# Reordering the warm-up matmuls and the first small-projection matmuls in the opening phase

A Trainium2 kernel in Tile, reviewed for correctness before it was run.

## The reference

~~~python
import math
import jax, jax.numpy as jnp
from jax import lax
import numpy as np
D_MODEL = 1024
BATCH = 1
SEQ = 512
DEPTH = 1
N_META = 16
BLOCK_Q = 128
RMS_EPS = 1e-6
MLA_HEADS = 16
MLA_Q_RANK = 256
MLA_KV_RANK = 128
MLA_NOPE_DIM = 64
MLA_ROPE_DIM = 32
MLA_V_DIM = 64
MLA_WIDTH = MLA_HEADS * MLA_V_DIM
MLA_SCALE = 1.0 / math.sqrt(MLA_NOPE_DIM + MLA_ROPE_DIM)
ROPE_THETA = 10000.0
FOX_HEADS = 16
FOX_HEAD_DIM = 64
FOX_WIDTH = FOX_HEADS * FOX_HEAD_DIM
FOX_SCALE = 1.0 / math.sqrt(FOX_HEAD_DIM)
IN_SPLITS = (MLA_Q_RANK, MLA_KV_RANK, MLA_ROPE_DIM, MLA_WIDTH,
             FOX_WIDTH, FOX_WIDTH, FOX_WIDTH, FOX_HEADS, FOX_WIDTH,
             D_MODEL, D_MODEL)
IN_WIDTH = sum(IN_SPLITS)
kernel_name = 'hybrid_mla_fox_gated_merge'
def rmsnorm(x, g):
    xf = x.astype(jnp.float32)
    y = xf * lax.rsqrt(jnp.mean(xf * xf, axis=-1, keepdims=True) + RMS_EPS)
    return (y * g.astype(jnp.float32)).astype(x.dtype)
def rope(x, pos):
    half = x.shape[-1] // 2
    inv_freq = ROPE_THETA ** (-jnp.arange(half, dtype=jnp.float32) / half)
    ang = pos.astype(jnp.float32)[:, None] * inv_freq[None, :]
    cos, sin = jnp.cos(ang), jnp.sin(ang)
    x1 = x[..., :half].astype(jnp.float32)
    x2 = x[..., half:].astype(jnp.float32)
    return jnp.concatenate([x1 * cos - x2 * sin, x1 * sin + x2 * cos], axis=-1).astype(x.dtype)
def causal_block_attention(q, k, v, scale, cum=None):
    B, H, L, _ = q.shape
    n_real = L - N_META
    nb = n_real // BLOCK_Q
    key_pos = jnp.arange(L)
    def attend(qb, qpos, cq=None):
        s = jnp.einsum('bhqd,bhkd->bhqk', qb, k, preferred_element_type=jnp.float32) * scale
        if cq is not None:
            s = s + (cq[..., :, None] - cum[:, :, None, :])
        s = jnp.where(key_pos[None, :] <= qpos[:, None], s, -jnp.inf)
        p = jax.nn.softmax(s, axis=-1)
        return jnp.einsum('bhqk,bhkd->bhqd', p.astype(v.dtype), v)
    out_meta = attend(q[:, :, :N_META], key_pos[:N_META],
                      None if cum is None else cum[:, :, :N_META])
    def to_blocks(a):
        a = a[:, :, N_META:]
        a = a.reshape((B, H, nb, BLOCK_Q) + a.shape[3:])
        return jnp.moveaxis(a, 2, 0)
    xs = (to_blocks(q), key_pos[N_META:].reshape(nb, BLOCK_Q))
    if cum is not None:
        xs = xs + (to_blocks(cum),)
    out_real = lax.map(lambda args: attend(*args), xs)
    out_real = jnp.moveaxis(out_real, 0, 2).reshape(B, H, n_real, v.shape[-1])
    return jnp.concatenate([out_meta, out_real], axis=2)
def setup_inputs(seed: int = 0) -> dict:
    key = jax.random.key(seed)
    ks = jax.random.split(key, 13)
    f32 = jnp.float32
    def gain(k, n):
        return 1.0 + 0.1 * jax.random.normal(k, (DEPTH, n), f32)
    def dense(k, fan_in, fan_out):
        return jax.random.normal(k, (DEPTH, fan_in, fan_out), f32) * fan_in ** -0.5
    return {
        'x': jax.random.normal(ks[0], (BATCH, SEQ, D_MODEL), f32),
        'meta_tokens': jax.random.normal(ks[1], (N_META, D_MODEL), f32),
        'pre_norm_g': gain(ks[2], D_MODEL),
        'w_in': dense(ks[3], D_MODEL, IN_WIDTH),
        'fox_forget_b': jax.random.uniform(ks[4], (DEPTH, FOX_HEADS), f32, 1.0, 4.0),
        'mla_q_norm_g': gain(ks[5], MLA_Q_RANK),
        'mla_kv_norm_g': gain(ks[6], MLA_KV_RANK),
        'w_uq': dense(ks[7], MLA_Q_RANK, MLA_HEADS * (MLA_NOPE_DIM + MLA_ROPE_DIM)),
        'w_ukv': dense(ks[8], MLA_KV_RANK, MLA_HEADS * (MLA_NOPE_DIM + MLA_V_DIM)),
        'w_br_mla': dense(ks[9], MLA_WIDTH, D_MODEL),
        'w_br_fox': dense(ks[10], FOX_WIDTH, D_MODEL),
        'w_out': dense(ks[11], D_MODEL, D_MODEL),
        'post_norm_g': gain(ks[12], D_MODEL),
    }
def reference(x, meta_tokens, pre_norm_g, w_in, fox_forget_b, mla_q_norm_g, mla_kv_norm_g,
              w_uq, w_ukv, w_br_mla, w_br_fox, w_out, post_norm_g):
    B, S, D = x.shape
    L = S + N_META
    pos = jnp.arange(L)
    h = jnp.concatenate([jnp.broadcast_to(meta_tokens[None].astype(x.dtype), (B, N_META, D)), x], axis=1)
    split_idx = np.cumsum(IN_SPLITS)[:-1].tolist()
    def fox_heads(t):
        return t.reshape(B, L, FOX_HEADS, FOX_HEAD_DIM).transpose(0, 2, 1, 3)
    for l in range(DEPTH):
        u = rmsnorm(h, pre_norm_g[l])
        proj = u @ w_in[l]
        (cq, ckv, k_pe_raw, z_mla, fq, fk, fv, f_logit, z_fox, gate_a, gate_b) = jnp.split(proj, split_idx, axis=-1)
        q = (rmsnorm(cq, mla_q_norm_g[l]) @ w_uq[l]).reshape(B, L, MLA_HEADS, MLA_NOPE_DIM + MLA_ROPE_DIM).transpose(0, 2, 1, 3)
        kv = (rmsnorm(ckv, mla_kv_norm_g[l]) @ w_ukv[l]).reshape(B, L, MLA_HEADS, MLA_NOPE_DIM + MLA_V_DIM).transpose(0, 2, 1, 3)
        q_nope, q_pe = q[..., :MLA_NOPE_DIM], q[..., MLA_NOPE_DIM:]
        k_nope, v_mla = kv[..., :MLA_NOPE_DIM], kv[..., MLA_NOPE_DIM:]
        k_pe = rope(k_pe_raw, pos)[:, None]
        q_m = jnp.concatenate([q_nope, rope(q_pe, pos)], axis=-1)
        k_m = jnp.concatenate([k_nope, jnp.broadcast_to(k_pe, (B, MLA_HEADS, L, MLA_ROPE_DIM))], axis=-1)
        o_mla = causal_block_attention(q_m, k_m, v_mla, MLA_SCALE)
        o_mla = o_mla.transpose(0, 2, 1, 3).reshape(B, L, MLA_WIDTH)
        y_mla = (o_mla * jax.nn.silu(z_mla)) @ w_br_mla[l]
        log_f = jax.nn.log_sigmoid((f_logit + fox_forget_b[l]).astype(jnp.float32)).transpose(0, 2, 1)
        cum = jnp.cumsum(log_f, axis=-1)
        o_fox = causal_block_attention(fox_heads(fq), fox_heads(fk), fox_heads(fv), FOX_SCALE, cum)
        o_fox = o_fox.transpose(0, 2, 1, 3).reshape(B, L, FOX_WIDTH)
        y_fox = (o_fox * jax.nn.silu(z_fox)) @ w_br_fox[l]
        mixed = (jax.nn.sigmoid(gate_a) * y_mla + jax.nn.sigmoid(gate_b) * y_fox) @ w_out[l]
        h = h + rmsnorm(mixed, post_norm_g[l])
    return h[:, N_META:]
_drawn_inputs = setup_inputs
def setup_inputs(seed=0):
    import zlib
    import numpy as np
    out = dict(_drawn_inputs(seed))
    spreads = {}
    factors = {}
    for name, (base, spread) in spreads.items():
        noise = np.random.default_rng([zlib.crc32(name.encode()), seed]).standard_normal(out[name].shape)
        drawn = base * np.exp(spread * noise) if base else spread * noise
        out[name] = __import__('jax').numpy.asarray(drawn.astype(out[name].dtype))
    for name, factor in factors.items():
        out[name] = (out[name] * factor).astype(out[name].dtype)
    return out
~~~

## The kernel before

This version passed the check below.

Parts that the change does not touch are left out, as marked.

~~~python
import math
from contextlib import ExitStack, nullcontext
import numpy as np
import concourse.bass as bass
import concourse.tile as tile
from concourse import mybir
from concourse.masks import make_identity
from concourse._compat import with_exitstack
F32 = mybir.dt.float32
F32R = mybir.dt.float32r
F16 = mybir.dt.float16
BF16 = mybir.dt.bfloat16
I32 = mybir.dt.int32
AF = mybir.ActivationFunctionType
ALU = mybir.AluOpType
AX = mybir.AxisListType
PSUM = bass.MemoryType.PSUM
DRAM = bass.MemoryType.DRAM
D = 1024
S = 512
META = 16
L = S + META
NH = 16
KD = D // 128
EPS = 1e-6
R_Q = 256
R_KV = 128
NOPE = 64
ROPE = 32
HD = 64
THETA = 10000.0
O_CQ, O_ZM, O_FQ, O_FK, O_FV, O_F, O_ZF, O_GA, O_GB = 0, 416, 1440, 2464, 3488, 4512, 4528, 5552, 6576
NSM = R_Q + R_KV + ROPE + NH
SC_MLA = 1.0 / math.sqrt(NOPE + ROPE)
SC_FOX = 1.0 / math.sqrt(HD)
NEG = -1.0e30
PSCALE = 512.0
GRP = ((0, 1, 2), (3,))
SF_STEP = 272
PN_STEP = 5
HALF = 272
ROW = 64
# ... lines 43 to 45 left out
def block_kernel(ctx: ExitStack, tc: tile.TileContext, x, meta_tokens, pre_norm_g, w_in, fox_forget_b,
# ... lines 47 to 56 left out
    const = ctx.enter_context(tc.tile_pool(name="const", bufs=1))
    dram = ctx.enter_context(tc.tile_pool(name="dram", bufs=1, space=DRAM))
    ident = const.tile([128, 128], F32, tag="ident", name="ident")
    make_identity(nc, ident)
    eps_t = const.tile([128, 32], F32, tag="eps", name="eps_t")
    nc.gpsimd.memset(eps_t[:, 0:1], EPS)
    nc.gpsimd.memset(eps_t[:, 1:2], 4.0 * EPS)
    uT0 = [const.tile([128, KD, ROW + L - META], F32R, tag=n, name=n) for n in ("uTh", "uTl")]
    uTh, uTl = (t[:, :, ROW - META :] for t in uT0)
    padp = ctx.enter_context(tc.tile_pool(name="padp", bufs=1, side="right"))
    pad = padp.tile([128, 56], F32, tag="pad", name="pad")
    c_dram = dram.tile([2, NH, L], F32, tag="cdram", name="c_dram")
    qpe_dram = dram.tile([NH, 2, 2, 16, S], F32, tag="qpedram", name="qpe_dram")
    wp = ctx.enter_context(tc.tile_pool(name="wp", bufs=3))
# ... lines 71 to 85 left out
    def wload(srcs):
        uid[0] += 1
        u = uid[0]
        raw = wp.tile([128, 1024], F32, tag="wraw", name=f"wraw{u}")
# ... lines 90 to 102 left out
    def wsplit(ld):
        u, raw, parts, n = ld
        wh, wl = (wp.tile([128, 1024], F32R, tag=t, name=f"{t}{u}") for t in ("wh", "wl"))
# ... lines 106 to 130 left out
    thp = ctx.enter_context(tc.tile_pool(name="thp", bufs=5, side="right"))
    cctx = ExitStack()
    cqk = cctx.enter_context(tc.tile_pool(name="cqk", bufs=1))
    cTh = cqk.tile([128, 3, L], F32R, tag="cTh", name="cTh")
    cTl = cqk.tile([128, 3, L], F32R, tag="cTl", name="cTl")
    accp = ctx.enter_context(tc.tile_pool(name="accp", bufs=3, space=PSUM))
    def acc(name):
        return accp.tile([128, 512], F32, tag="acc", name=name)
# ... lines 139 to 167 left out
    REAL = [slice(META, L)]
    ALLT = [slice(0, HALF), slice(HALF, L)]
# ... lines 170 to 181 left out
    hlp = fctx.enter_context(tc.tile_pool(name="hlp", bufs=2))
    fx = fctx.enter_context(tc.tile_pool(name="fx", bufs=1))
    CT = fx.tile([128, L], F32R, tag="CT", name="CT")
    ONE = fx.tile([128, 128], F32R, tag="ONE", name="ONE")
    KP = [fx.tile([128, L], F32R, tag=n, name=n) for n in ("KPH", "KPL")]
    nc.vector.memset(f32(CT), 0.0)
    nc.vector.memset(f32(ONE), 0.0)
    for h in range(2):
        nc.vector.memset(f32(ONE[64 * h : 64 * h + 2, :]), 1.0)
    hls = {}
    def hl_done(key, n, w):
        def done(i, ps):
            if i == 0:
                hls[key] = hlp.tile([128, 2, n], F32R, tag=f"hl{key[0]}", name="hl" + "".join(map(str, key)))
            hl = hls[key]
            o = w * i
            w_ = min(w, n - o)
            with tc.high_priority(offset=30):
                halved[key, i] = nc.scalar.copy(hl[:, 0, o : o + w_], ps).ins
                lowered[key, i] = split_lo(nc.vector, hl[:, 1, o : o + w_], ps, hl[:, 0, o : o + w_]).ins
        return done
    def q_fox(pr):
        return unit(f"fq{pr}", win_w(O_FQ, pr), u_act, KD, REAL, hl_done(("q", 1, pr), S, S))
    def k_fox(pr):
        halves = hl_done(("k", 1, pr), L, HALF)
        def done(i, ps):
            halves(i, ps)
            if pr and i:
                for h in range(2):
                    with tc.issue_after(first_t[0]) if pr == 1 else nullcontext():
                        dma(f32(CT[64 * h : 64 * h + 2, :]), c_dram[:, 2 * pr + h, :])
        return unit(f"fk{pr}", win_w(O_FK, pr), u_act, KD, ALLT, done)
    lctx = ExitStack()
    with ExitStack() as ph:
        pa = ph.enter_context(tc.tile_pool(name="pa", bufs=2))
        pa1 = ph.enter_context(tc.tile_pool(name="pa1", bufs=1))
        pal = lctx.enter_context(tc.tile_pool(name="pal", bufs=1, side="right"))
        ppt = ph.enter_context(tc.tile_pool(name="ppt", bufs=2, space=PSUM))
        pps = ph.enter_context(tc.tile_pool(name="pps", bufs=2, space=PSUM, side="right"))
        warm = pa1.tile([1, 16], F32, tag="warm", name="warm")
        pin = tc.keep_in_program_order
        hts = {}
        halves = (slice(0, 512), slice(512, D))
        def load_h(t):
            pool, tag = (wp, "wraw") if t < 3 else (pa, "ht")
            hts[t] = pool.tile([128, D], F32, tag=tag, name=f"ht{t}")
            if t == 0:
                nc.sync.dma_start(hts[t][:, halves[0]], x2[0:128, halves[0]])
                pin(nc.scalar.dma_start(hts[t][:, halves[1]], x2[0:128, halves[1]]))
            elif t < 4:
                nc.sync.dma_start(hts[t], x2[128 * t : 128 * t + 128])
            else:
                nc.sync.dma_start(hts[t][0:META], meta_tokens)
        load_h(0)
        pin(nc.scalar.activation(warm[:, 0:1], eps_t[0:1, 0:1], AF.Sqrt))
        wf = pa1.tile([128, KD, NH], F32, tag="wf", name="wf")
        nc.gpsimd.dma_start(wf, win[:, :, O_F : O_F + NH])
        nc.gpsimd.memset(f32(KP[1]), 0.0)
        g8 = pa1.tile([KD, 128], F32, tag="g8", name="g8")
        nc.sync.dma_start(g8, pre_norm_g[0].rearrange("(k p) -> k p", p=128))
        gcol = pa1.tile([128, KD], F32, tag="gcol", name="gcol")
        load_h(1)
        wsh = pa1.tile([128, KD, NSM], F32R, tag="wsh", name="wsh")
        wsl = pa1.tile([128, KD, NSM], F32R, tag="wsl", name="wsl")
        wsr = []
        nsm0 = NSM - NH
        for c in range(4):
            r = pa.tile([128, 2, nsm0], F32, tag="wsr", name=f"wsr{c}", bufs=4)
            nc.sync.dma_start(r, win[:, 2 * c : 2 * c + 2, 0:nsm0])
            wsr.append(r)
        def small_hi(c, copy):
            return copy(wsh[:, 2 * c : 2 * c + 2, 0:nsm0], wsr[c])
        def small_lo(c, eng):
            cs = slice(2 * c, 2 * c + 2)
            return eng.tensor_tensor(out=wsl[:, cs, 0:nsm0], in0=wsr[c], in1=f32(wsh[:, cs, 0:nsm0]), op=ALU.subtract)
        for t in (2, 4, 3):
            load_h(t)
        gq = pa1.tile([128, R_Q + R_KV], F32, tag="gq", name="gq")
        nc.sync.dma_start(gq[:, 0:R_Q], mla_q_norm_g[0:1].broadcast_to([128, R_Q]))
        nc.sync.dma_start(gq[:, R_Q:], mla_kv_norm_g[0:1].broadcast_to([128, R_KV]))
        rt = pa1.tile([128, 5, 4, 16], F32, tag="rt", name="rt")
        nc.sync.dma_start(rt, rope_tok)
        fb = pa1.tile([NH, 1], F32, tag="fb", name="fb")
        nc.sync.dma_start(fb, fox_forget_b.rearrange("a h -> h a"))
        fa = pal.tile([NH, 3, L], F32, tag="fa", name="fa")
        nc.gpsimd.memset(fa[:, 2], 0.0)
        fT = pal.tile([NH, L], F32, tag="fT", name="fT")
        def rstd(dst, ss, n, epsc, rows, pin=lambda ins: ins):
            pin(nc.scalar.activation(dst, ss, AF.Sqrt, bias=eps_t[:rows, epsc : epsc + 1], scale=1.0 / n))
            pin(nc.vector.reciprocal(dst, dst))
        hns, sts, pts0, squared = {}, {}, {}, {}
        def squares(t, pin):
            rows = 128 if t < 4 else META
            ht = hts[t]
            hn = hns[t] = pa.tile([128, D], F32, tag="hn", name=f"hn{t}", bufs=3)
            st1 = sts[t] = pa.tile([128, 16], F32, tag="st1", name=f"st1_{t}")
            if t == 0:
                pin(nc.scalar.activation(hn[:, halves[0]], ht[:, halves[0]], AF.Square, accum_out=st1[:, 2:3]))
                pin(nc.vector.tensor_tensor_reduce(out=hn[:, halves[1]], in0=ht[:, halves[1]], in1=ht[:, halves[1]], scale=1.0,
                                                   scalar=0.0, op0=ALU.mult, op1=ALU.add, accum_out=st1[:, 3:4]))
                pin(nc.vector.tensor_scalar(out=st1[:, 0:1], in0=st1[:, 2:3], scalar1=1.0 / D, scalar2=EPS, op0=ALU.mult,
                                            op1=ALU.add))
                pin(nc.scalar.activation(st1[:, 1:2], st1[:, 3:4], AF.Sqrt, bias=st1[:, 0:1], scale=1.0 / D))
                pin(nc.vector.reciprocal(st1[:, 1:2], st1[:, 1:2]))
            else:
                pin(nc.scalar.activation(hn[:rows], ht[:rows], AF.Square, accum_out=st1[:rows, 0:1]))
                rstd(st1[:rows, 1:2], st1[:rows, 0:1], D, 0, rows, pin)
        def scaled(t, pin):
            rows = 128 if t < 4 else META
            for sl in halves if t == 0 else [slice(0, D)]:
                pin(nc.vector.tensor_scalar(out=hns[t][:rows, sl], in0=hts[t][:rows, sl], scalar1=sts[t][:rows, 1:2],
                                            scalar2=None, op0=ALU.mult))
        def turn(t):
            rows = 128 if t < 4 else META
            for half in range(2):
                pt = acc(f"pt{t}_{half}").rearrange("p (a b) -> p a b", a=4) if t in (1, 4) else \
                    ppt.tile([128, 4, 128], F32, tag="pt", name=f"pt{t}_{half}")
                pts0[t, half] = pt
                for kk in range(4):
                    k = 4 * half + kk
                    tps(pt[:, kk, :rows], hns[t][:rows, 128 * k : 128 * k + 128], ident[:rows, :rows])
        def turned(t, lo, ks, pin):
            rows, d0 = (128, META + 128 * t) if t < 4 else (META, 0)
            for k in ks:
                src = pts0[t, k // 4][:, k % 4, :rows]
                hi, gk = uTh[:, k, d0 : d0 + rows], gcol[:, k : k + 1]
                if lo:
                    pin(nc.vector.scalar_tensor_tensor(out=uTl[:, k, d0 : d0 + rows], in0=src, scalar=gk, in1=f32(hi),
                                                       op0=ALU.mult, op1=ALU.subtract))
                else:
                    pin(nc.scalar.activation(hi, src, AF.Copy, scale=gk))
        def turned_all(t):
            rows, d0 = (128, META + 128 * t) if t < 4 else (META, 0)
            for half in range(2):
                um = pa.tile([128, 4, 16], F32, tag="um", name=f"um{t}_{half}")
                ks, ts = slice(4 * half, 4 * half + 4), slice(d0, d0 + rows)
                nc.vector.tensor_tensor(out=um, in0=pts0[t, half][:, :, :rows], op=ALU.mult,
                                        in1=gcol[:, ks].unsqueeze(2).broadcast_to([128, 4, rows]))
                nc.scalar.copy(uTh[:, ks, ts], um)
                split_lo(nc.vector, uTl[:, ks, ts], um, uTh[:, ks, ts])
        psms = {}
        def small(t, which, ks=range(KD)):
            d0, q0 = (META + 128 * t, 0) if t < 4 else (0, R_Q)
            if t not in psms:
                psms[t] = acc("psm4")[:, 0:NSM] if t == 4 else pps.tile([128, NSM], F32, tag="psm", name=f"psm{t}")
            ts = slice(d0, d0 + 128)
            for k in ks:
                for q, (u, w) in enumerate(((uTh, wsh), (uTl, wsh), (uTh, wsl))):
                    if q in which:
                        mm(psms[t][:, q0:], u[:, k, ts], w[:, k, q0:], start=(k == 0 and q == 0),
                           stop=(k == KD - 1 and q == 2))
        def back(t):
            rows, d0, q0 = (128, META + 128 * t, 0) if t < 4 else (META, 0, R_Q)
            psm = psms[t]
            sm = pa.tile([128, NSM], F32, tag="sm", name=f"sm{t}")
            st2 = pa.tile([128, 16], F32, tag="st2", name=f"st2_{t}")
            k0 = R_Q + R_KV
            both = [(a, b, i) for a, b, i in ((0, R_Q, 0), (R_Q, k0, 1)) if a >= q0]
            for a, b, i in both:
                squared[t] = nc.scalar.activation(sm[:rows, a:b], psm[:rows, a:b], AF.Square, scale=(b - a) ** -0.5,
                                                  accum_out=st2[:rows, i : i + 1]).ins
            tm = pa.tile([128, 2, 2, 16], F32, tag="tm", name=f"tm{t}")
            for i in range(2):
                for cs in range(2):
                    nc.vector.tensor_tensor(out=tm[:rows, i, cs], in0=psm[:rows, k0 + 16 * i : k0 + 16 * i + 16],
                                            in1=rt[:rows, t, 2 * i + cs], op=ALU.mult)
            nc.vector.tensor_tensor(out=sm[:rows, k0 : k0 + 32].rearrange("p (a b) -> p a b", a=2), in0=tm[:rows, 0],
                                    in1=tm[:rows, 1], op=ALU.add)
            rstd(st2[:rows, 2 + both[0][2] : 4], st2[:rows, both[0][2] : 2], 1, 0, rows)
            nc.scalar.copy(sm[:rows, k0 + 32 :], psm[:rows, k0 + 32 :])
            for a, b, i in both:
                nc.vector.scalar_tensor_tensor(out=sm[:rows, a:b], in0=psm[:rows, a:b], scalar=st2[:rows, 2 + i : 3 + i],
                                               in1=gq[:rows, a:b], op0=ALU.mult, op1=ALU.mult)
            return sm
        def latent(t, sm):
            rows, d0, q0 = (128, META + 128 * t, 0) if t < 4 else (META, 0, R_Q)
            k0 = R_Q + R_KV
            pc = pps.tile([128, 4, 128], F32, tag="pc", name=f"pc{t}", bufs=1)
            i0 = q0 // 128
            for i in range(i0, 3):
                tps(pc[:, i, :rows], sm[:rows, 128 * i : 128 * i + 128], ident[:rows, :rows])
            tps(pc[0 : ROPE + NH, 3, :rows], sm[:rows, k0:NSM], ident[:rows, :rows])
            ds = slice(d0, d0 + rows)
            with tc.high_priority(offset=60):
                nc.scalar.copy(cTh[:, i0:3, ds], pc[:, i0:3, :rows])
                nc.scalar.copy(KP[0][0:ROPE, ds], pc[0:ROPE, 3, :rows])
                nc.scalar.activation(fT[:, ds], pc[ROPE : ROPE + NH, 3, :rows], AF.Identity, bias=fb)
                split_lo(nc.vector, cTl[:, i0:3, ds], pc[:, i0:3, :rows], cTh[:, i0:3, ds])
                split_lo(nc.vector, KP[1][0:ROPE, ds], pc[0:ROPE, 3, :rows], KP[0][0:ROPE, ds])
        order = tc.manual_schedule(engines={mybir.EngineType.PE})
        ph.enter_context(order)
        free = lambda ins: ins
        spun = acc("spun")
        for _ in range(8):
            mm(spun, ONE, CT[:, 0:512], start=True, stop=True)
        gps = ppt.tile([128, 4, 128], F32, tag="pt", name="gps")
        tps(gps[:, 0, 0:KD], g8, ident[0:KD, 0:KD])
        squares(0, pin)
        scaled(0, pin)
        pin(nc.vector.tensor_copy(gcol, gps[:, 0, 0:KD]))
        turn(0)
        for _ in range(4):
            mm(spun, ONE, CT[:, 0:512], start=True, stop=True)
        squares(1, pin)
        scaled(1, pin)
        pin(nc.gpsimd.tensor_copy(wsh[:, :, nsm0:], wf))
        for c in range(4):
            pin(small_hi(c, nc.gpsimd.tensor_copy))
        turn(1)
        turned(0, 0, range(KD), pin)
        turned(0, 1, range(KD), pin)
        pin(nc.gpsimd.tensor_tensor(out=wsl[:, :, nsm0:], in0=wf, in1=f32(wsh[:, :, nsm0:]), op=ALU.subtract))
        for c in (0, 1):
            pin(small_lo(c, nc.gpsimd))
        turned(1, 0, range(KD), pin)
        turned(1, 1, range(KD), pin)
        small(0, (0, 1))
        small(1, (0, 1))
        for c in (2, 3):
            pin(small_lo(c, nc.vector))
        squares(2, pin)
        scaled(2, pin)
        squares(4, pin)
        scaled(4, pin)
        squares(3, pin)
        scaled(3, pin)
        small(0, (2,))
        sms = {0: back(0)}
        turn(2)
        turn(4)
        small(1, (2,))
        turned_all(4)
        turned(2, 0, range(KD), free)
        turned(2, 1, range(KD), free)
        sms[1] = back(1)
        three, first_half, second_half = (0, 1, 2), range(KD // 2), range(KD // 2, KD)
        small(4, three)
        sms[4] = back(4)
        latent(0, sms[0])
        turn(3)
        turned(3, 0, range(KD), free)
        turned(3, 1, range(KD), free)
        small(2, three, first_half)
        latent(1, sms[1])
        small(2, three, second_half)
        sms[2] = back(2)
        small(3, three, first_half)
        latent(4, sms[4])
        small(3, three, second_half)
        sms[3] = back(3)
        latent(2, sms[2])
        qk = q_fox(0) + k_fox(0)
        behind[:] = [squared[1]]
        run(qk[:7])
        latent(3, sms[3])
        nc.scalar.activation(fa[:, 0], fT, AF.Abs)
        nc.scalar.activation(fa[:, 0], fa[:, 0], AF.Exp, scale=-1.0)
        nc.scalar.activation(fa[:, 0], fa[:, 0], AF.Ln, bias=1.0)
        nc.vector.scalar_tensor_tensor(out=fa[:, 1], in0=fT, scalar=0.0, in1=fa[:, 0], op0=ALU.min, op1=ALU.subtract)
        run(qk[7:])
        with tc.issue_after(lowered[("k", 1, 0), 1]):
            nc.vector.tensor_tensor_scan(out=fa[:, 0], data0=fa[:, 1], data1=fa[:, 2], initial=0.0, op0=ALU.add,
                                         op1=ALU.add)
        ch = pal.tile([NH, 2, L], F32R, tag="ch", name="ch")
        with tc.issue_after(halved[("k", 1, 0), 1]):
            nc.scalar.activation(ch[:, 0], fa[:, 0], AF.Copy, scale=-1.0 / SC_FOX)
            nc.scalar.activation(pad[0:1, 0:1], eps_t[0:1, 0:1], AF.Exp)
        nc.vector.scalar_tensor_tensor(out=ch[:, 1], in0=fa[:, 0], scalar=-1.0 / SC_FOX, in1=f32(ch[:, 0]),
                                       op0=ALU.mult, op1=ALU.subtract)
        for i in range(2):
            for h in range(2):
                nc.sync.dma_start(f32(CT[64 * h + i : 64 * h + i + 1, :]), f32(ch[h : h + 1, i]))
        for i in range(2):
            sums_out.append(nc.sync.dma_start(c_dram[i], f32(ch[:, i])).ins)
    gctx = ctx.enter_context(ExitStack())
    PAIRED = [i + 4 * j for i in range(4) for j in range(2)]
    gates = [(i, 1) for i in range(KD)] + [(i, 0) for i in PAIRED]
    def gate_unit():
        i, br = gates.pop(0)
        def done(_, ps):
            ths[i, br] = thp.tile([128, S], F32, tag="th", name=f"th{i}{br}")
            nc.scalar.activation(ths[i, br], ps, AF.Tanh, scale=0.5)
        return unit(f"pg{i}{br}", win_w((O_GA, O_GB)[br], i), u_act, KD, REAL, done)
    with ExitStack() as att:
        att.enter_context(tc.manual_schedule(engines={mybir.EngineType.PE}))
        ac = att.enter_context(tc.tile_pool(name="ac", bufs=1))
        aw = att.enter_context(tc.tile_pool(name="aw", bufs=2))
        stp = att.enter_context(tc.tile_pool(name="stp", bufs=4, space=PSUM))
        ovp = att.enter_context(tc.tile_pool(name="ovp", bufs=1, space=PSUM))
        QP = ac.tile([128, S], F32R, tag="QP", name="QP")
        maskt = ac.tile([128, L + 16], BF16, tag="maskt", name="maskt")
        nc.gpsimd.memset(maskt, 0.0)
        nc.gpsimd.affine_select(out=maskt[:, 400:L], in_=maskt[:, 400:L], pattern=[[-1, 128]], base=0,
                                channel_multiplier=1, compare_op=ALU.is_ge, fill=NEG)
        pn = [ac.tile([128, 2, n, 128], F16, tag=f"pn{g}", name=f"pn{g}") for g, n in enumerate((17, 9))]
        pts = [ac.tile([128, 9, 512], F16, tag=f"pt{h}", name=f"pt{h}") for h in range(2)]
        vh = ac.tile([128, 9, 128], F16, tag="vh", name="vh")
        vps = [ac.tile([128, 9, 128], F16, tag=f"vp{s}", name=f"vp{s}") for s in range(2)]
        nc.gpsimd.memset(vh[:, 0], 0.0)
        for b in range(4):
            nc.gpsimd.memset(pn[b // 3][:, :, PN_STEP * b % 15, :], 0.0)
        gT = []
        wuqh = wuq.rearrange("p k (h e) -> p k h e", e=NOPE + ROPE)
        def load_qp(pr):
            dma(f32(QP), qpe_dram[2 * pr : 2 * pr + 2].rearrange("h i x f s -> (h i x f) s"))
        def q_mla(pr):
            ld = []
            def load():
                if not ld:
                    ld.append(wload([wuq[:, :, 192 * pr : 192 * pr + 192], wukv[:, 256 * pr : 256 * pr + 256]]))
            def get():
                load()
                u, raw, _, _ = ld[0]
                wh, wl = (wp.tile([128, 1024], F32R, tag=t, name=f"{t}{u}") for t in ("wh", "wl"))
                cuts = [(raw[:, 0:384].rearrange("p (b e) -> p b e", e=96)[:, :, 0:NOPE], lambda t: t[:, 0:256].rearrange("p (b e) -> p b e", e=NOPE)),
                        (raw[:, 384:640].rearrange("p (h a e) -> p a h e", h=2, a=2), lambda t: t[:, 256:512].rearrange("p (a h e) -> p a h e", a=2, h=2))]
                for src, to in cuts:
                    with tc.issue_after(behind[0]) if behind else nullcontext():
                        nc.scalar.copy(to(wh), src)
                for src, to in cuts:
                    split_lo(nc.gpsimd, to(wl), src, to(wh))
                w = mw[pr] = [(wh[:, o : o + 128], wl[:, o : o + 128]) for o in range(0, 512, 128)]
                return (lambda k: w[k][0]), (lambda k: w[k][1])
            get.load = load
            halves = hl_done(("q", 0, pr), S, S)
            def q_done(i, ps):
                halves(i, ps)
                if pr:
                    load_qp(pr)
            return unit(f"mq{pr}", get, cq_act, 2, REAL, q_done)
        def pe_unit(g):
            def room():
                if g == 0:
                    return [p.rearrange("p a b -> p (a b)")[:, 0 : 8 * S].bitcast(F32).rearrange("p (c s) -> p c s", c=4)
                            for p in pts]
                return gT[0][:, 4:8], gT[1][:, 4:8]
            def results(x):
                if g == 0:
                    return gT[x][:, 4:6]
                return room()[x][:, 2:4]
            if g == 0:
                nc.sync.dma_start(room()[0][:, 0:2], rope_pe)
            out = []
            w = {}
            def half(xi, ws=None):
                if ws:
                    w[0] = ws
                return (lambda k: w[0][2 * xi + k][0]), (lambda k: w[0][2 * xi + k][1])
            def srcs():
                if g:
                    tc.keep_in_program_order(nc.sync.dma_start(room()[0][:, 0:2], rope_pe))
                return [wuqh[:, k, 8 * g : 8 * g + 8, NOPE + 16 * x : NOPE + 16 * x + 16]
                        for x in range(2) for k in range(2)]
            for xi in range(2):
                get = (lambda: half(1)) if xi else weights(srcs, lambda ws: half(0, ws))
                def done(i, ps, xi=xi):
                    r0, tt = room()
                    for cs in range(2):
                        nc.vector.tensor_tensor(out=tt[:, 2 * xi + cs], in0=ps, in1=r0[:, cs], op=ALU.mult)
                out += unit(f"ppe{g}{xi}", get, cq_act, 2, REAL, done)
            def rest(x):
                tt, rr = room()[1], results(x)
                nc.gpsimd.tensor_tensor(out=tt[:, x], in0=tt[:, x], in1=tt[:, 3 - x], op=(ALU.subtract, ALU.add)[x])
                hi, lo = rr[:, 0], rr[:, 1]
                nc.gpsimd.tensor_copy(hi.bitcast(F32R), tt[:, x])
                split_lo(nc.gpsimd, lo.bitcast(F32R), tt[:, x], hi)
                if g:
                    store(x, 0, 8)
                else:
                    for h in range(2):
                        for i in range(2):
                            r = 64 * h + 32 * i + 16 * x
                            dma(f32(QP[r : r + 16]), rr[16 * h : 16 * h + 16, i])
            def store(x, a, b):
                for i in range(2):
                    dma(qpe_dram[8 * g + a : 8 * g + b, i, x], results(x)[16 * a : 16 * b, i])
            return out, rest, store
        mw = {}
        def k_mla(pr):
            return unit(f"mk{pr}", lambda: by_k(mw[pr][2], 1), ckv_act, 1, ALLT, hl_done(("k", 0, pr), L, HALF))
        vsc = {}
        def v_unit(br, pr):
            st = {}
            if br == 0:
                get = lambda: by_k(mw[pr][3], 1)
                nk, act = 1, ckv_act
            else:
                get, nk, act = win_w(O_FV, pr), KD, u_act
            def done(i, ps):
                if i == 0:
                    st["sc"] = aw.tile([128, 16], F32, tag="vsc", name=f"vsc{br}{pr}", bufs=4)
                    st["ps"] = ps
                sc = st["sc"]
                nc.vector.tensor_reduce(out=sc[:, i : i + 1], in_=ps, op=ALU.max, axis=AX.X, apply_absolute_value=True)
                if i == 0:
                    return
                nc.vector.tensor_scalar(out=sc[:, 2:3], in0=sc[:, 0:1], scalar1=sc[:, 1:2], scalar2=None, op0=ALU.max)
                nc.vector.tensor_single_scalar(out=sc[:, 2:3].bitcast(I32), in_=sc[:, 2:3].bitcast(I32),
                                               scalar=0x7F800000, op=ALU.bitwise_and)
                nc.vector.tensor_scalar(out=sc[:, 2:3], in0=sc[:, 2:3], scalar1=2.0 ** -100, scalar2=2.0 ** -14,
                                        op0=ALU.max, op1=ALU.mult)
                nc.vector.reciprocal(sc[:, 3:4], sc[:, 2:3])
                nc.gpsimd.tensor_scalar(out=sc[:, 4:5], in0=sc[:, 2:3], scalar1=0.5 / PSCALE, scalar2=None, op0=ALU.mult)
                lead = st["ps"][:, 0:META]
                nc.scalar.activation(vh[:, 0, 0:64].rearrange("p (r c) -> p r c", c=32)[:, :, 0:META],
                                     lead.unsqueeze(1).broadcast_to([128, 2, META]), AF.Copy, scale=sc[:, 3:4])
                parts = [(vh[:, 0, 64 : 64 + META], lead, vh[:, 0, 0:META])]
                for q, p in enumerate((st["ps"][:, META:], ps)):
                    p = p.rearrange("p (j c) -> p j c", c=128)
                    hi, lo = (vh[:, 4 * q + 1 : 4 * q + 5].rearrange("p (j l) c -> p j l c", l=2)[:, :, l] for l in range(2))
                    nc.scalar.activation(hi, p, AF.Copy, scale=sc[:, 3:4])
                    parts.append((lo, p, hi))
                for lo, p, hi in parts:
                    nc.vector.scalar_tensor_tensor(out=lo, in0=p, scalar=sc[:, 3:4], in1=hi, op0=ALU.mult, op1=ALU.subtract)
                vsc[br, pr] = sc[:, 4:5]
            def tr():
                dma(vps[br], vh.rearrange("p t c -> p (t c)"), nc.sync.dma_start_transpose)
            return unit(f"v{br}{pr}", get, act, nk, ALLT, done), [(0, tr)]
        sils = {}
        def z_unit(br, pr):
            def done(i, pz):
                sil = aw.tile([128, S], F32, tag="sil", name=f"sil{br}{pr}")
# ... lines 604 to 610 left out
        def attention(br, pr):
# ... lines 612 to 626 left out
            def scores(g):
                banks = (((0, 0, 144, 0), (1, 0, 272, 144)), ((2, 0, 400, 0),)) if g == 0 else \
                    (((3, 0, HALF, 0),), ((3, HALF, L - HALF, 0),))
                def fn():
                    if g == 0:
                        for t in ("nb", "su", "ri"):
                            sums[t] = aw.tile([128, 2, 4], F32, tag=t, name=f"{t}{nm_}")
                    sfs[g] = aw.tile([128, 2, (2 * SF_STEP + 400, L)[g]], F32, tag=f"sf{g}", name=f"sf{nm_}{g}", bufs=1)
                    for ib, parts in enumerate(banks):
                        ps = [stp.tile([128, 512], F32, tag="st", name=f"st{nm_}{g}{ib}{h}") for h in range(2)]
# ... lines 637 to 656 left out
            def norm(g):
                def fn():
# ... lines 659 to 662 left out
                    mt = aw.tile([128, 2, nb_, META], F32, tag=f"mt{g}", name=f"mt{nm_}{g}", bufs=1)
# ... lines 664 to 688 left out
            def values():
                po = ovp.tile([128, 512], F32, tag="ov", name=f"ov{nm_}")
# ... lines 691 to 745 left out
        gpool = gctx.enter_context(tc.tile_pool(name="gpool", bufs=1, side="right"))
        gT += [gpool.tile([128, KD, S], F32, tag=n, name=n) for n in ("gT0", "gT1")]
# ... lines 748 to 803 left out
    with ExitStack() as mg:
        mg.enter_context(tc.manual_schedule(engines={mybir.EngineType.PE}))
        m1 = mg.enter_context(tc.tile_pool(name="m1", bufs=1, side="right"))
        mgg = ExitStack()
        m2 = mgg.enter_context(tc.tile_pool(name="m2", bufs=1))
        HK = KD // 2
        gh, gl = (m2.tile([128, KD, S], F32R, tag=n, name=n) for n in ("gh", "gl"))
        tb = [m1.tile([128, HK, 512], F32, tag=f"tb{n}", name=f"tb{n}") for n in range(4)]
        a1 = [m1.tile([128, HK, 256], F32R, tag=n, name=n) for n in ("a1h", "a1l")]
        a2 = [m1.tile([128, HK, S], F32R, tag=n, name=n) for n in ("a2h", "a2l")]
# ... lines 814 to 873 left out
        o1 = mg.enter_context(tc.tile_pool(name="o1", bufs=1))
        op5 = mg.enter_context(tc.tile_pool(name="op5", bufs=5, space=PSUM))
        yo, xr = (o1.tile([128, 4, D], F32, tag=n, name=n) for n in ("yo", "xr"))
        gp = o1.tile([128, D], F32, tag="gp", name="gp")
        ss = pad[:, 16:32].rearrange("p (t n) -> p t n", t=4)
        jk = op5.tile([128, 512], F32, tag="po", name="jk")
# ... lines 880 to 918 left out
        X, Z = ([op5.tile([128, 512], F32, tag="po", name=f"{n}{r}") for r in range(2)] for n in "xz")
        Y = [acc(f"y{r}") for r in range(2)]
# ... lines 921 to 963 left out
_INS = ['x', 'meta_tokens', 'pre_norm_g', 'w_in', 'fox_forget_b', 'mla_q_norm_g', 'mla_kv_norm_g', 'w_uq', 'w_ukv',
        'w_br_mla', 'w_br_fox', 'w_out', 'post_norm_g']
_OUTS = [((1, S, D), 'float32')]
def _rope_tables():
# ... lines 968 to 976 left out
    pe = np.stack([np.tile(cos[META:].T, (8, 1)), np.tile(sin[META:].T, (8, 1))], axis=1)
    return {'rope_tok': tok, 'rope_pe': np.ascontiguousarray(pe)}
def kernel(**inputs):
# ... lines 980 to 986 left out
    for name in _INS + ['rope_tok', 'rope_pe']:
        a = np.ascontiguousarray(inputs[name] if name in inputs else tables[name])
        arrays[f"in_{name}_dram"] = a
        args.append(nc.dram_tensor(f"in_{name}_dram", a.shape, _mybir.dt.from_np(a.dtype), kind="ExternalInput").ap())
    for i, (shape, dtype) in enumerate(_OUTS):
        dt = _mybir.dt.from_np(np.dtype(dtype))
        args.append(nc.dram_tensor(f"out_{i}_dram", shape, dt, kind="ExternalOutput").ap())
# ... lines 994 to 998 left out
~~~

## The change

While the first token tiles are normalised and transposed, the tensor engine runs dummy matmuls to keep its clock up. This version drops one of the four dummies after `turn(0)` and issues the first two contraction steps of tile 0's small projection in that place. The remaining six steps stay where the whole projection was. The sum over the contraction, and the later pass with the low weight halves, are meant to stay the same.

~~~diff
--- before.py
+++ after.py
@@ -379,10 +379,11 @@
         squares(0, pin)
         scaled(0, pin)
         pin(nc.vector.tensor_copy(gcol, gps[:, 0, 0:KD]))
         turn(0)
-        for _ in range(4):
+        for _ in range(3):
             mm(spun, ONE, CT[:, 0:512], start=True, stop=True)
+        small(0, (0, 1), range(2))
         squares(1, pin)
         scaled(1, pin)
         pin(nc.gpsimd.tensor_copy(wsh[:, :, nsm0:], wf))
         for c in range(4):
@@ -394,9 +395,9 @@
         for c in (0, 1):
             pin(small_lo(c, nc.gpsimd))
         turned(1, 0, range(KD), pin)
         turned(1, 1, range(KD), pin)
-        small(0, (0, 1))
+        small(0, (0, 1), range(2, KD))
         small(1, (0, 1))
         for c in (2, 3):
             pin(small_lo(c, nc.vector))
         squares(2, pin)
~~~

## The check

The check is the build for the chip, then a run in the instruction-level simulator with its race detector on. The run must end, and the outputs must be finite and agree with the reference within bounds. The ways it can end:

A. it passes
B. a data race: two accesses to the same memory (SBUF, PSUM or DRAM) that nothing orders, a PSUM bank conflict among them
C. a semaphore race: a wait that different increments can meet, or an increment or clear that is not ordered with a wait and can change what the wait sees
D. deadlock or hang: instructions wait on each other for ever, whether the build finds the cycle, the simulator stops, or the run times out
E. NaN or inf turns up in an output or on the way
F. wrong values: finite, but they differ from the reference by more than the check allows
G. a read of memory that was never written or still holds another tile's data, or an access out of bounds
H. the build refuses the kernel: no space, an operand or instruction that the hardware rules do not allow, or a check of the builder such as low-precision accumulation
I. the chip stops the program with an error

## The review, before the run

**Order of the moved matmuls against their producers (highest risk).** `small(0, (0, 1), range(2))` now stands directly after the dummies and before `squares(1, pin)`. It emits four matmuls, k = 0, 1 with q = 0, 1. They read `uTh[:, k, 16:144]`, `uTl[:, k, 16:144]` and `wsh[:, k, 0:432]`.

- `uTh` for tile 0 is written by `turned(0, 0, range(KD), pin)`, and `uTl` by `turned(0, 1, range(KD), pin)`. Both calls come after `turn(1)`, so later in the program than the new reads.
- `wsh[:, :, 0:416]` is written by `pin(small_hi(c, nc.gpsimd.tensor_copy))`. Columns 416:432 are written by `pin(nc.gpsimd.tensor_copy(wsh[:, :, nsm0:], wf))`. Both come after the new reads too.
- For k = 0, 1 the needed weight chunk is c = 0. It is loaded into `wsr[0]` earlier, but it is not yet copied into `wsh`.

Tile derives dependencies from the order in which the code issues accesses. A read issued before its write gets no read-after-write edge. Instead the later write becomes a write-after-read that waits for the matmul. So the four matmuls cannot slide behind their producers.

`pin` does not help, because it only fixes the order of the instructions it wraps. The closures `turned` and `small_hi` emit when they are called, and nothing shown calls them earlier.

**Is there an older write that makes the reads legal?** `wsh` is a fresh `pa1` tile (`bufs=1`), and nothing before this point writes it. It has not even had the first write at which Tile gives it a slot. `uT0` is allocated in `const`; no shown line fills columns 16:144 of the `uTh`/`uTl` views before `turned(0, …)`. Left-out lines 71 to 85 might touch the padding columns, but they could not hold tile 0's activations.

So all four matmuls consume never-written data. If the builder lets this through, the simulator's fill is NaN. If the simulator let the read through as well, it would enter `psm0` at `start=(k == 0 and q == 0)`, and every later accumulation into that bank would keep it.

**PSUM accumulation.** The split itself is sound. There are 4 + 12 matmuls for q = 0, 1 and 8 from `small(0, (2,))`, so 24 as before. One start falls at k = 0, q = 0 and one stop at k = 7, q = 2. `psm0` has its own bank (432 of 512 fp32 columns), so holding the group open across `turn(1)` disturbs no other group.

**PSUM slots.** `accp` has 3, `ppt` 2, and `pps` two `psm` plus one `pc`, which makes 8 banks. `psm0` takes its slot earlier, and `psm1` takes the second. `spun`, `pt1_0` and `pt1_1` fit the three `acc` slots. No slot wait is added.

**Deadlock.** The late writers wait for matmuls on PE that precede them, and `turn(1)` needs `hns[1]` and `ident`. The access edges show no cycle. A scheduler that made the reader wait for a slot granted only at the later first write of `wsh` could stall at build, so some chance stays there.

**Races.** The write-after-read edges order `turned(0, …)` and `small_hi` behind the matmuls. No unordered pair appears.

**Other details.** Dummies go from 8 + 4 to 8 + 3, and `spun` is never read. Shapes, dtypes and the `k` slices are unchanged. `psms` is filled at the first call and reused by `if t not in psms`.

**Least trusted place:** the new `small(0, (0, 1), range(2))` line, above all its read of `wsh`. The same fault could be reported as a read of unwritten memory, as NaN downstream, or as a builder refusal. The most direct description is the unwritten read.

Chances: A 2%, B 2%, C 1%, D 8%, E 16%, F 3%, G 60%, H 7%, I 1%.

Forecast: G.

## The result

The version read memory that it had not written, or went out of bounds.

~~~text
RuntimeError: Attempt to read data for sbuf tensor uTh_68 (id: 8) accessed memory that's uninitialized
~~~

## The repair

A later version passed the same check. Against the failing version:

~~~diff
--- before.py
+++ after.py
@@ -376,27 +376,27 @@
             mm(spun, ONE, CT[:, 0:512], start=True, stop=True)
         gps = ppt.tile([128, 4, 128], F32, tag="pt", name="gps")
         tps(gps[:, 0, 0:KD], g8, ident[0:KD, 0:KD])
         squares(0, pin)
         scaled(0, pin)
         pin(nc.vector.tensor_copy(gcol, gps[:, 0, 0:KD]))
         turn(0)
         for _ in range(3):
             mm(spun, ONE, CT[:, 0:512], start=True, stop=True)
-        small(0, (0, 1), range(2))
         squares(1, pin)
         scaled(1, pin)
         pin(nc.gpsimd.tensor_copy(wsh[:, :, nsm0:], wf))
         for c in range(4):
             pin(small_hi(c, nc.gpsimd.tensor_copy))
-        turn(1)
         turned(0, 0, range(KD), pin)
         turned(0, 1, range(KD), pin)
+        small(0, (0, 1), range(2))
+        turn(1)
         pin(nc.gpsimd.tensor_tensor(out=wsl[:, :, nsm0:], in0=wf, in1=f32(wsh[:, :, nsm0:]), op=ALU.subtract))
         for c in (0, 1):
             pin(small_lo(c, nc.gpsimd))
         turned(1, 0, range(KD), pin)
         turned(1, 1, range(KD), pin)
         small(0, (0, 1), range(2, KD))
         small(1, (0, 1))
         for c in (2, 3):
             pin(small_lo(c, nc.vector))
~~~

## Which parts matter

Each of these was run through the same check:

- only the part of the repair at lines 391 to 394 (from `turn(1)`) of the failing version: read memory that it had not written, or went out of bounds, as before

## Why

**The fault.** The added line `small(0, (0, 1), range(2))` stands directly after the three dummy matmuls that follow `turn(0)`. It emits four matmuls, for k = 0, 1 and q = 0, 1. With `d0 = META + 128 * t` = 16 for t = 0, they read `uTh[:, k, 16:144]` or `uTl[:, k, 16:144]`, together with `wsh[:, k, 0:432]`.

None of these regions has been written at that point in the code:

- `turned(0, 0, range(KD), pin)` writes `uTh[:, k, 16:144]`, the very columns read. It stands below the new line.
- `turned(0, 1, range(KD), pin)` writes the matching columns of `uTl`, also below.
- `wsh` is filled by `pin(nc.gpsimd.tensor_copy(wsh[:, :, nsm0:], wf))` and by `pin(small_hi(c, nc.gpsimd.tensor_copy))`, also below.

Dependencies are recorded in the order in which the code issues the accesses. A read issued before its write therefore gets no edge from that write. The later write is ordered behind the read instead. So the four matmuls could not drift behind their producers either.

The first of the four, k = 0 and q = 0, reads `uTh` and `wsh`. The simulator stopped with "Attempt to read data for sbuf tensor uTh_68 (id: 8) accessed memory that's uninitialized". The message does not say which matmul raised it; k = 0, q = 0 is the first that could. `wsh` and `uTl` are just as unwritten there, but no message names them.

**The repair.** Two edits together remove the fault. The early `small(0, (0, 1), range(2))` is deleted, and the same call is put after `turned(0, 1, range(KD), pin)`. By then all three sources have been issued as writes, so each read gets its read-after-write edge. This cures the fault: the same four products are computed, now from real data.

Both halves of the move are needed:

- The run that changed only the lines from `turn(1)` on kept the early call. It added the later one and moved `turn(1)`, and it failed as before. Adding the call in the right place does not help while the early one stays.
- Deleting the early call without the later one would lose k = 0, 1 for q = 0, 1. It would also lose the only `start=(k == 0 and q == 0)` of the group. This is by reading and was not run.

Moving `turn(1)` below the small projection appears to have nothing to do with the fault. It reads `hns[1]` and `ident` and writes `pts0[1, half]`; it touches neither `uTh`, `uTl` nor `wsh`. Its place decides whether the tensor engine does those transposes before or after the four matmuls.

By reading, a smaller repair is to move the one `small` line to just after `turned(0, 1, range(KD), pin)` and leave `turn(1)` where it was. This was not run.

The evidence does not settle whether `turn(1)` had to move for any other reason, such as time.

## On a chip

Yes, by the code: the four matmuls would multiply whatever bytes `uTh`, `uTl` and `wsh` held and leave the sums in `psms[0]`. The later call covers only `range(2, KD)` for these two passes, so the bad terms stay and spread through `back(0)` and `latent(0, sms[0])` as wrong values. No chip run is shown, and nothing in the code would raise an error there.

## The review in hindsight

The review was right in letter and cause. The deciding step was to list each operand of the moved call against its writer and find that "Both calls come after `turn(1)`, so later in the program than the new reads." It then closed the two ways out: `pin` does not bring a producer forward, and the later writes wait for the matmuls, which keeps the matmuls in front.

One point of emphasis was not borne out by the message. The review called the line least trusted "above all its read of `wsh`", while the tool named `uTh`. Both are unwritten at that line, and the review had listed both, so the forecast did not depend on it.

The 8% for a stall, on the thought that a reader might wait for the slot of `wsh`, did not come about. The failure was a read of uninitialised memory.

## What to carry to other kernels

When a call is moved earlier to fill idle time, list every tensor it reads and find the lines that write the data it needs into each region read; those lines must stand above the new place. Automatic dependency tracking orders accesses as the code issues them, so it cannot make a read wait for a write issued later. When a repair moves a call, check that the old call is gone as well: the run that added the call lower down and kept the old one failed as before.
